# A change to a kernel

A Trainium2 kernel in raw Bass. Each change is traced through the code before it is run; then its result is given, and at the end why.

## The inputs

From the reference program:

~~~python
D_MODEL = 1024
BATCH = 1
SEQ = 256
DEPTH = 2
N_A_LAYERS = DEPTH // 2
N_B_LAYERS = DEPTH - N_A_LAYERS
POOL_WINDOWS = (2, 4, 8, 16)
N_POOL_GROUPS = len(POOL_WINDOWS)
POOL_GROUP = D_MODEL // N_POOL_GROUPS
HEAD_DIM = 128
N_HEADS = D_MODEL // HEAD_DIM
MOBA_BLOCK = 256
MOBA_TOPK = 3
Q_CHUNK = 64
D_FF = ((8 * D_MODEL // 3 + 255) // 256) * 256
ROPE_THETA = 10000.0
EPS = 1e-6
N_SUBLAYERS = 3
N_MOD = 3 * N_SUBLAYERS
MACARON_WEIGHT = 0.5
DEPTH_2 = 1
CHUNK = 64
Q_BLOCK = 128
SSM_WIDTH = 1024
SSM_GROUP = 16
SSM_GROUPS = SSM_WIDTH // SSM_GROUP
SSM_STATE = 64
DT_MIN = 1e-3
DT_MAX = 1e-1
MLA_HEADS = 16
QK_NOPE = 64
QK_ROPE = 32
V_HEAD = 64
Q_LORA = 256
KV_LORA = 256
MLA_WIDTH = MLA_HEADS * V_HEAD
ROPE_BASE = 10000.0
IN_SPLITS = (SSM_WIDTH, SSM_WIDTH, Q_LORA, KV_LORA, QK_ROPE, MLA_WIDTH, D_MODEL, D_MODEL)
IN_WIDTH = sum(IN_SPLITS)
_drawn_inputs = setup_inputs
def setup_inputs(seed=0):
    out = dict(first_inputs(seed))
    for name, value in second_inputs(seed + 1).items():
        if name != "x":
            out[name + "_2"] = value
    return out
def setup_inputs(seed=0):
    import zlib
    import numpy as np
    out = dict(_drawn_inputs(seed))
    spreads = {}
    factors = {'kv_norm': 5.585,
     'k_norm': 8.0,
     'q_norm': 8.0,
     'b_ada_2': 5.838,
     'g_pre_2': 8.0,
     'ssm_log_dt_2': 31.88,
     'ssm_a_re_2': 64.0,
     'ssm_a_im_2': 24.328,
     'ssm_b_re_2': 36.48,
     'ssm_b_im_2': 36.208,
     'ssm_c_re_2': 35.024,
     'ssm_c_im_2': 37.456,
     'b_glu_2': 64.0,
     'g_q_norm_2': 8.0,
     'g_kv_norm_2': 8.0,
     'g_post_2': 64.0}
    for name, (base, spread) in spreads.items():
        noise = np.random.default_rng([zlib.crc32(name.encode()), seed]).standard_normal(out[name].shape)
        drawn = base * np.exp(spread * noise) if base else spread * noise
        out[name] = __import__('jax').numpy.asarray(drawn.astype(out[name].dtype))
    for name, factor in factors.items():
        out[name] = (out[name] * factor).astype(out[name].dtype)
    return out
~~~

## The kernel

This version passes the check below. Parts that the changes do not touch are left out, as marked.

~~~python
from contextlib import ExitStack
import numpy as np
import concourse.bass as bass
from concourse import mybir
F32 = mybir.dt.float32
F32R = mybir.dt.float32r
I32 = mybir.dt.int32
ALU = mybir.AluOpType
ACT = mybir.ActivationFunctionType
AX = mybir.AxisListType.X
P = 128
D = 1024
KT = D // P
T = 256
# ... lines 15 to 17 left out
HEADS_1, HEAD_DIM = 8, 128
HEADS_2, QK_2, V_2 = 16, 96, 64
# ... lines 20 to 23 left out
UNIT, N_UNITS = {}, 0
for _name, _n in PHASES:
    UNIT[_name] = N_UNITS
# ... lines 27 to 32 left out
G_FIRST = [1, 1, 1, 0]
SEGMENTS = [[(5, "silu")], [(5, "silu")], [(5, "silu")], [(1, "silu"), (3, "c2"), (1, None)]]
G_FFN = [4, 16, 27, 38]
M_LAYER = [0, 88]
# ... lines 37 to 51 stand in the diff
        continue
    _from = TILE_UNITS.get(_name, (_name, 0, 1))
    for _k in range(_n):
        if _name == "att2+zm":
# ... lines 56 to 72 left out
CON, NC_ = {}, 0
# ... lines 74 to 84 left out
def att2_tile(g):
# ... lines 86 to 90 left out
def build_program(nc, stream, gstream, vecs_d, cons_d, mask2_d, band_d, xin, pos_d, ssm_b, ssm_c, out):
    with ExitStack() as ctx:
        def sb(name, shape, dt=F32):
            return ctx.enter_context(nc.sbuf_tensor(name, shape, dt))
        def sem(name):
            return ctx.enter_context(nc.semaphore(name))
# ... lines 97 to 100 left out
        x_hi = sb("x_hi", [P, KT, T], F32R)
        x_lo = sb("x_lo", [P, KT, T], F32R)
        a_hi = sb("a_hi", [P, KT, T], F32R)
        a_lo = sb("a_lo", [P, KT, T], F32R)
# ... lines 105 to 110 left out
        chunk_t = sb("chunk_t", [P, 2, 32, NCH])
        ssm_s = sb("ssm_s", [P, 20, 32])
        coef = sb("coef", [P, 9, 32])
# ... lines 114 to 119 stand in the diff
        def region_at(col, shape):
            v = arena[:, col:col + int(np.prod(shape))]
            names = "abcd"[:len(shape)]
            kw = {names[i]: shape[i] for i in range(1, len(shape))}
            return v.rearrange(f"p ({' '.join(names)}) -> p {' '.join(names)}", **kw) if kw else v
        def region(kb, shape):
            return region_at(kb * 256, shape)
# ... lines 127 to 131 left out
        kT = region(40, [HEADS_1, T])
        v1 = region(48, [2, D])
        t_buf = region(56, [KT, T])
        qT = region(64, [HEADS_1, T])
        t_kv = region(64, [KT, T])
# ... lines 137 to 143 stand in the diff
        v2 = region(40, [2, D])
        ym, zm = region(8, [KT, 2, T])[:, :, 0], region(8, [KT, 2, T])[:, :, 1]
        lat_raw, lat_sq, lat_n = region(64, [4, T]), region(68, [4, T]), region(72, [4, T])
# ... lines 147 to 150 left out
        ws2 = [(region(48, [4, T]), region(52, [2, 384])), (region(56, [4, T]), region(60, [2, 384]))]
# ... lines 152 to 162 left out
        o_raw = region(8, [KT, T])
        acc4 = ctx.enter_context(nc.psum_tensor("acc4", [P, 4, 512], F32))
        tiles = ctx.enter_context(nc.psum_tensor("tiles", [P, 2, 512], F32))
# ... lines 166 to 171 stand in the diff
        used = sem("used")
        g_landed = [sem(f"g_landed{i}") for i in range(2)]
        g_step = sem("g_step")
        g_done = sem("g_done")
        g_red = sem("g_red")
        vec_in, con_in, x_in, pos_in = sem("vec_in"), sem("con_in"), sem("x_in"), sem("pos_in")
        y_bank = sem("y_bank")
        band_in, pz_done = sem("band_in"), sem("pz_done")
        one_in, den_done = sem("one_in"), sem("den_done")
        b_in, c_in, mask_in, out_st = sem("b_in"), sem("c_in"), sem("mask_in"), sem("out_st")
        freed = {"d": sem("freed_d"), "a": sem("freed_a")}
        part_done = sem("part_done")
        x_upd = sem("x_upd")
        sq_done, nrm_done, rt_done = sem("sq_done"), sem("nrm_done"), sem("rt_done")
        t_done, xh_done, xl_done = sem("t_done"), sem("xh_done"), sem("xl_done")
        silu_done, hh_done, h_done = sem("silu_done"), sem("hh_done"), sem("h_done")
        dve_s, act_s, pool_s = sem("dve_s"), sem("act_s"), sem("pool_s")
        csilu_done, ang_done, sin_done = sem("csilu_done"), sem("ang_done"), sem("sin_done")
        hcos_done = sem("hcos_done")
# ... lines 191 to 196 stand in the diff
        lsq_done, lsum_done, lrt_done = sem("lsq_done"), sem("lsum_done"), sem("lrt_done")
        krot_done, kr_done, kb_done = sem("krot_done"), sem("kr_done"), sem("kb_done")
        qrot_done, qrope_done = sem("qrot_done"), sem("qrope_done")
        base_done = sem("base_done")
        tab_done, cc_done = sem("tab_done"), sem("cc_done")
        bu_done, bu_free, zz_done, y_done = sem("bu_done"), sem("bu_free"), sem("zz_done"), sem("y_done")
        yp_done, gel_done, gv_done = sem("yp_done"), sem("gel_done"), sem("gv_done")
        zm_done = sem("zm_done")
        vs_done, zp_done = sem("vs_done"), sem("zp_done")
        fin_done = sem("fin_done")
        done_sem = {"used": used, "part": part_done}
        def wait_tile(eng, o):
            which, n = FINISHED[o]
            eng.wait_ge(done_sem[which], n)
        def wait_freed(eng, o):
            who, n = freed_count(o)
            eng.wait_ge(freed[who], n)
        def vec(name, a=0, n=1):
            return vecs[:, VEC[name] + a:VEC[name] + a + n]
        def con(name, n):
            return cons[:, CON[name]:CON[name] + n]
        ident, ones = con("ident", P), con("ones", P)
        cos1, sin1 = con("cos1", T), con("sin1", T)
# ... lines 220 to 227 left out
        def load_unit(sp, u, slot, i=0):
# ... lines 229 to 231 left out
        def split_hi(act, u, i=0):
            act.wait_ge(landed[u % LAND], i * (16 * 12 // LAND) + 16 * (u // LAND + 1))
            if u >= RING:
                act.wait_ge(used, i * 12 + (u - RING + 1))
            nc.scalar.copy(w_hi[:, u % RING], land[:, u % LAND]).then_inc(hi_done, 1)
        def split_lo(dve, u, i=0):
            dve.wait_ge(hi_done, i * 12 + (u + 1))
            nc.vector.tensor_tensor(w_lo[:, u % RING], land[:, u % LAND], w_hi[:, u % RING].bitcast(F32),
                                    ALU.subtract).then_inc(lo_done, 1)
        def products(pe, outs, pairs, start=True, stop=True, **kw):
            last = None
            for n, (lh, ll, rh, rl) in enumerate(pairs):
                first, end = start and n == 0, stop and n == len(pairs) - 1
                nc.tensor.matmul(outs, lh, rh, start=first, stop=False, **kw)
                nc.tensor.matmul(outs, lh, rl, start=False, stop=False, **kw)
                last = nc.tensor.matmul(outs, ll, rh, start=False, stop=end, **kw)
            return last
        def w_tile(u, a, n):
            return w_hi[:, u % RING, a:a + n], w_lo[:, u % RING, a:a + n]
        block = ctx.enter_context(nc.Block())
        @block.sync
        def _(sp):
# ... lines 254 to 268 left out
            sp.dma_start(cons[:, n_first:], cons_d[:, n_first:]).then_inc(con_in, 16)
            for k in range(LAND):
                load_unit(sp, k, k)
            sp.dma_start(pos_i[64:96].bitcast(I32), pos_d).then_inc(pos_in, 16)
            sp.dma_start(band, band_d).then_inc(band_in, 16)
            for f in range(4):
# ... lines 275 to 294 left out
                    units("pool", 2)
                elif f == 1:
                    units("kv", 16)
# ... lines 298 to 304 stand in the diff
            sp.wait_ge(al_done, 4)
            sp.wait_ge(kb_done, 1)
            sp.dma_start(c_raw, ssm_c).then_inc(c_in, 16)
            units("zm", 8)
            units("glm", 6)
            wait_tile(sp, att2_tile(7))
            sp.dma_start(b_sb, ssm_b).then_inc(b_in, 16)
            for u in range(UNIT["glm"] + 6, N_UNITS):
                load_unit(sp, u, u % LAND)
            for k in range(KT):
                sp.wait_ge(fin_done, k + 1)
                sp.dma_start(out[:, k], x[:, k]).then_inc(out_st, 16)
            sp.wait_ge(out_st, 16 * KT)
        @block.tensor
        def _(pe):
# ... lines 320 to 332 left out
            def column_unit(u, o, hi, lo, split_sem=None, before=0, n_out=P):
                wait_bank(pe, o)
                pe.wait_ge(lo_done, u + 1)
                for k in range(KT):
                    if split_sem is not None:
                        pe.wait_ge(split_sem, before + k + 1)
                    pair = (*w_tile(u, k * n_out, n_out), hi[:, k], lo[:, k])
                    m = products(pe, tiles[0:n_out, o % 2, 0:T], [pair], start=(k == 0), stop=(k == KT - 1))
                m.then_inc(used, 1)
            def first_units(u, outs, hi, lo, before, one_bank=False):
                for c in range(2):
                    pe.wait_ge(lo_done, u + c + 1)
                    for k in range(KT):
# ... lines 346 to 348 left out
                        nc.tensor.matmul(outs[c], lh, hi[:, k], start=(k == 0 and not (c and one_bank)), stop=False,
                                         skip_group_check=True)
# ... lines 351 to 358 left out
            def first_columns(u, o, before):
                wait_bank(pe, o)
                wait_bank(pe, o + 1)
                first_units(u, [tiles[:, o % 2, 0:T], tiles[:, (o + 1) % 2, 0:T]], x_hi, x_lo, before)
# ... lines 363 to 436 left out
                nc.tensor.matmul(nrm[:], con("rot1", P), rope_kn, start=True, stop=True).then_inc(hrot_done, 1)
            def head_steps(n0, h):
                if h in (5, 7, 9, 11):
                    head_rot(n0 + (h - 5) // 2)
                if h in (2, 4, 6, 8):
                    head_sum(n0 + h // 2 - 1)
            rot2 = cons[0:QK_2, CON["rot2"]:CON["rot2"] + QK_2]
            def attention(n0, groups, tile, qq, kk, vv, parts, vdim, ws, ready, beside=None):
# ... lines 445 to 493 left out
            for q in range(2):
# ... lines 495 to 504 left out
                m.then_inc(used, 1)
# ... lines 506 to 525 left out
            for k in range(KT):
                u = UNIT["kv"] + 8 + k
                pe.wait_ge(lo_done, u + 1)
                for tt in range(2):
                    rows = (x_hi[:, k, tt * P:(tt + 1) * P], x_lo[:, k, tt * P:(tt + 1) * P])
                    for c in range(2):
                        m = products(pe, acc4[:, 2 * tt + c], [(*rows, *w_tile(u, c * 512, 512))], start=(k == 0),
                                     stop=(k == KT - 1))
                m.then_inc(used, 1)
# ... lines 535 to 554 stand in the diff
            first_columns(UNIT["lat"], TILE["lat"], KT * 7)
            for n in range(2, 4):
                column_unit(UNIT["lat"] + n, TILE["lat"] + n, x_hi, x_lo)
# ... lines 558 to 566 left out
            wait_freed(pe, TILE["kr"])
# ... lines 568 to 571 left out
            for n in range(4):
                u = UNIT["qup"] + n
                pe.wait_ge(lo_done, u + 1)
                if n == 0:
                    pe.wait_ge(al_done, 4)
                for pair in range(2):
# ... lines 578 to 583 left out
                    m.then_inc(used if pair else part_done, 1)
            for n in range(4):
                u = UNIT["kvup"] + n
                pe.wait_ge(lo_done, u + 1)
# ... lines 588 to 602 left out
                m.then_inc(used, 1)
                for g in (2 * n, 2 * n + 1):
                    wait_freed(pe, TILE["qup"] + g)
                    if g >= 2:
# ... lines 607 to 613 stand in the diff
                if s == 0:
                    pe.wait_ge(b_in, 16)
                if s >= 2:
# ... lines 617 to 661 left out
        def _(act):
            chain = [0]
            def link(ins):
                chain[0] += 1
                ins.then_inc(act_s, 1)
                act.wait_ge(act_s, chain[0])
            def split(name, a, b):
                for n in range(a, b):
                    split_hi(act, UNIT[name] + n)
            def squares(n, ready, last_unit=None, beside=None):
                nc.scalar.activation(eps_root, con("eps", 1), ACT.Sqrt)
                for k in range(KT):
                    ready(k)
                    nc.scalar.square(t_buf[:, k], x[:, k]).then_inc(sq_done, 1)
                    if beside is not None and k < KT - 1:
                        split_hi(act, beside + k)
                act.wait_ge(nrm_done, n + 1)
                nc.scalar.activation(rx, nrm[:, 0:T], ACT.Sqrt, bias=con("eps", 1), scale=1.0 / D).then_inc(rt_done, 1)
                if last_unit is not None:
                    split_hi(act, last_unit)
                if beside is not None:
                    split_hi(act, beside + KT - 1)
# ... lines 684 to 686 left out
            def norm_hi_tile(stage, k, t, hi):
                act.wait_ge(t_done, KT * stage + k + 1)
                nc.scalar.activation(hi[:, k], t[:, k], ACT.Identity,
                                     bias=coef[:, stage, 8 + k:9 + k]).then_inc(xh_done, 1)
# ... lines 691 to 718 left out
            def head_root(n):
                act.wait_ge(hs_done, n + 1)
                if n:
                    act.wait_ge(kn_done, n)
                nc.scalar.activation(rh[:], nrm[:], ACT.Sqrt, bias=con("eps", 1),
                                     scale=1.0 / HEAD_DIM).then_inc(hrt_done, 1)
            def head_steps(n0, h, o0, heads):
                if h < HEADS_1 and h % 2:
                    wait_freed(act, o0 + h)
                    head_square(n0 + h // 2, heads[:, h - 1:h + 1])
                if h in (2, 4, 6, 8):
                    head_root(n0 + h // 2 - 1)
            def evacuate(o, src, dst, func=ACT.Copy, **kw):
                wait_tile(act, o)
                nc.scalar.activation(dst, src, func, **kw).then_inc(freed["a"], 1)
            def tile_of(name, n):
                return tiles[:, (TILE[name] + n) % 2, 0:T]
            def exps(n, g, ws, scale):
                sm, pt = ws[g % 2]
                act.wait_ge(mx_done, n + 1)
                for r in range(4):
                    nc.scalar.activation(sm[:, r], sm[:, r], ACT.Exp, bias=att_s[:, g % 2, 4 + r:5 + r], scale=scale,
                                         accum_out=att_s[:, g % 2, 8 + r:9 + r]).then_inc(ex_done, 1)
            def probs_t(n, g, ws, tile):
                sm, pt = ws[g % 2]
                act.wait_ge(pt_done, n + 1)
                if g >= 2:
                    wait_tile(act, tile(g - 2))
                nc.scalar.copy(pt, acc4[:, 2:4, 0:384]).then_inc(pe_done, 1)
# ... lines 748 to 762 left out
            squares(1, lambda k: act.wait_ge(x_upd, k + 1))
            norm_hi(1)
            split_hi(act, UNIT["ffn1"] + 1)
            act.wait_ge(used, UNIT["pool"] + 1)
            for tt in range(2):
                nc.scalar.copy(pool_z[:, tt, 0:512], acc4[:, 2 * tt]).then_inc(pz_done, 1)
            act.wait_ge(used, UNIT["pool"] + 2)
            for tt in range(2):
                nc.scalar.copy(pool_z[:, tt, 512:D], acc4[:, 2 * tt + 1]).then_inc(pz_done, 1)
            split_hi(act, UNIT["ffn1"] + 2)
            squares(2, lambda k: wait_freed(act, TILE["pool"] + k))
# ... lines 774 to 776 left out
            squares(3, lambda k: act.wait_ge(x_upd, KT + k + 1), UNIT["kv"] + 3)
# ... lines 778 to 785 left out
            act.wait_ge(used, UNIT["ffn2"])
            nc.scalar.copy(v1[:, 0], acc4[:, 0:2].rearrange("p a b -> p (a b)")).then_inc(v_done, 1)
            ffn(2, 4)
# ... lines 789 to 815 stand in the diff
                for _ in range(n):
                    if next_unit[0] < N_UNITS:
                        split_hi(act, next_unit[0])
                        next_unit[0] += 1
            for n in range(4):
                evacuate(TILE["lat"] + n, tile_of("lat", n), lat_raw[:, n])
                ahead()
                wait_freed(act, TILE["lat"] + n)
                nc.scalar.square(lat_sq[:, n], lat_raw[:, n]).then_inc(lsq_done, 1)
            evacuate(TILE["kr"], tile_of("kr", 0)[0:QK_2], kr_buf[0:QK_2, 0])
# ... lines 826 to 828 left out
            for n in range(KT):
                evacuate(TILE["u"] + n, tile_of("u", n), uT[:, n])
                ahead()
                if n == 1:
                    act.wait_ge(lsum_done, 1)
                    nc.scalar.activation(rh[:], nrm[:], ACT.Sqrt, bias=con("eps", 1),
                                         scale=1.0 / 256).then_inc(lrt_done, 1)
                if n == 3:
                    for k in range(4):
                        act.wait_ge(af_done, k + 1)
                        nc.scalar.copy(a_hi[:, k], lat_n[:, k]).then_inc(ah_done, 1)
# ... lines 840 to 844 left out
            for n in range(4):
                for pair in range(2):
                    o = TILE["kvup"] + 3 * n + pair
                    h = 4 * n + 2 * pair
                    evacuate(o, tiles[0:64, o % 2].rearrange("p (h t) -> p h t", h=2), k2[0:64, h:h + 2])
# ... lines 850 to 864 stand in the diff
            nc.scalar.activation(zm, zm, ACT.Silu).then_inc(zm_done, 1)
            for n in range(KT):
                act.wait_ge(af_done, 4 + n + 1)
                nc.scalar.copy(a_hi[:, n], t_buf[:, n]).then_inc(ah_done, 1)
# ... lines 869 to 871 left out
            def gelu_hi(f):
                act.wait_ge(gel_done, f + 1)
                nc.scalar.copy(a_hi[:, f], gel[:, f]).then_inc(ah_done, 1)
# ... lines 875 to 890 left out
            for n in range(KT):
                if n >= 2:
                    act.wait_ge(gv_done, n - 1)
                evacuate(TILE["glu"] + 2 * n, tile_of("glu", 2 * n), sig_t[:, n % 2], ACT.Sigmoid,
                         bias=vec("b_glu", 8 + n))
# ... lines 896 to 913 left out
        def _(dve):
# ... lines 915 to 917 left out
            def link(ins):
                chain[0] += 1
                ins.then_inc(dve_s, 1)
                dve.wait_ge(dve_s, chain[0])
# ... lines 922 to 951 left out
                link(V.tensor_tensor(coef[:, stage, 24:32], mods[:, col:col + 8], vec("bias", col, 8), ALU.add))
# ... lines 953 to 960 left out
                link(V.tensor_tensor(coef[:, stage, 24:32], mods[:, sc:sc + 8], vec("bias", sc, 8), ALU.add))
                link(V.scalar_tensor_tensor(out=coef[:, stage, 0:8], in0=coef[:, stage, 24:32], scalar=1.0,
                                            in1=vec(gname, g0, 8), op0=ALU.add, op1=ALU.mult))
                link(V.tensor_tensor(coef[:, stage, 8:16], mods[:, sh:sh + 8], vec("bias", sh, 8), ALU.add))
# ... lines 965 to 981 left out
            def update(k, src, stage, signal):
                V.scalar_tensor_tensor(out=x[:, k], in0=src, scalar=coef[:, stage, 16 + k:17 + k], in1=x[:, k],
                                       op0=ALU.mult, op1=ALU.add).then_inc(signal, 1)
            def ffn(f, stage, pre, gate_col, ahead_units, next_stage):
# ... lines 986 to 1008 left out
                hidden(f, 21, 0, 0)
                for u in ahead_units[:2]:
                    split_lo(dve, u)
# ... lines 1012 to 1018 stand in the diff
                norm_coef(next_stage)
                split_lo(dve, ahead_units[2])
            dve.wait_ge(csilu_done, 1)
            dve.wait_ge(vec_in, 16)
            for b in range(G_PRE):
                g_block(b)
                if b == 1:
                    dve.wait_ge(den_done, 1)
                    V.reciprocal(ssm_s[:, 12], ssm_s[:, 12]).then_inc(den_done, 1)
# ... lines 1028 to 1035 left out
            def split(units):
                for u in units:
                    split_lo(dve, u)
# ... lines 1039 to 1065 left out
            def head_rope(n, raw):
# ... lines 1067 to 1071 left out
                dve.wait_ge(hcos_done, n + 1)
                V.tensor_tensor(raw, rope_t[:, 0], rope_t[:, 1], ALU.add).then_inc(rope_done, 1)
            def head_steps(n0, h, heads, weight):
                if h in (5, 7, 9, 11):
                    n = (h - 5) // 2
                    head_rope(n0 + n, heads[:, 2 * n:2 * n + 2])
                if h in (3, 5, 7, 9):
                    n = (h - 3) // 2
                    head_norm(n0 + n, heads[:, 2 * n:2 * n + 2], weight)
# ... lines 1081 to 1090 left out
                    norm_lo(4, h - 9, t_kv, a_hi, a_lo)
            norm_lo(4, KT - 1, t_kv, a_hi, a_lo)
            dve.wait_ge(used, UNIT["ffn2"])
            V.tensor_copy(v1[:, 1], acc4[:, 2:4].rearrange("p a b -> p (a b)")).then_inc(v_done, 1)
# ... lines 1095 to 1101 stand in the diff
                V.tensor_tensor(sm.rearrange("p (h q) t -> p h (q t)", h=2), acc4[:, 0:2],
                                con("mask", 2 * T).unsqueeze(1).to_broadcast([P, 2, 2 * T]),
                                ALU.add).then_inc(sm_done, 1)
                dve.wait_ge(sm_done, n + 1)
                link(V.tensor_reduce(att_s[:, g % 2, 0:4], sm, AX, ALU.max))
                V.tensor_scalar(att_s[:, g % 2, 4:8], att_s[:, g % 2, 0:4], -scale, None, ALU.mult).then_inc(mx_done, 1)
            def normalise(n, g, ws):
                sm, pt = ws[g % 2]
                dve.wait_ge(ex_done, 4 * (n + 1))
                link(V.reciprocal(att_s[:, g % 2, 12:16], att_s[:, g % 2, 8:12]))
# ... lines 1112 to 1151 stand in the diff
                for _ in range(n):
                    if next_unit[0] < N_UNITS:
                        split_lo(dve, next_unit[0])
                        next_unit[0] += 1
            def a_part(k, src, ah, signal):
                dve.wait_ge(ah_done, ah)
                V.tensor_tensor(a_lo[:, k], src, a_hi[:, k].bitcast(F32), ALU.subtract).then_inc(signal, 1)
# ... lines 1159 to 1163 left out
            for n in range(KT):
# ... lines 1165 to 1173 left out
                if n == 4:
# ... lines 1175 to 1178 left out
                    V.tensor_tensor(kr_buf[R, 1], kr_buf[R, 1], kr_buf[R, 2], ALU.add).then_inc(kr_done, 1)
                    dve.wait_ge(af_done, 4)
                    for k in range(4):
# ... lines 1182 to 1188 stand in the diff
                    dve.wait_ge(qrope_done, g)
                dve.wait_ge(qrot_done, g + 1)
                V.tensor_tensor(rope_t[0:QK_2, 0], pair, c2, ALU.mult)
                rotated = acc4[0:QK_2, 2 + g % 2].rearrange("p (h t) -> p h t", h=2)
                link(V.tensor_tensor(rope_t[0:QK_2, 1], rotated, s2, ALU.mult))
# ... lines 1194 to 1213 stand in the diff
            wait_freed(dve, att2_tile(7))
            dve.wait_ge(zm_done, 1)
            for n in range(KT):
                V.tensor_tensor(t_buf[:, n], ym[:, n], zm[:, n], ALU.mult).then_inc(af_done, 1)
            dve.wait_ge(af_done, 4 + KT)
            def ssm_step(s):
# ... lines 1220 to 1231 left out
                V.tensor_tensor(v[:, 0], v[:, 0], m0, ALU.add).then_inc(bu_free, 1)
# ... lines 1233 to 1295 left out
            link(V.tensor_tensor(coef[:, 8, 24:32], mods[:, 176:184], vec("bias", 176, 8), ALU.add))
# ... lines 1297 to 1307 left out
        def _(pool):
            chain = [0]
            G = nc.gpsimd
            def link(ins):
                chain[0] += 1
                ins.then_inc(pool_s, 1)
                pool.wait_ge(pool_s, chain[0])
# ... lines 1315 to 1383 left out
            link(G.tensor_scalar(theta[R], tmp_a[R], con("invf", 1)[R], None, ALU.mult))
            reduce_angle(theta[R], ang[R, 1], ang[R, 0], tmp_a[R], tmp_b[R], pos_i[R])
            link(G.memset(rope2[0:64, 0], 1.0))
# ... lines 1387 to 1399 stand in the diff
            for half in (slice(0, 16), slice(16, 32)):
                fr, fi = (ssm_s[:, n, half].unsqueeze(2).to_broadcast([P, 16, 32]) for n in (13, 14))
                tmp = rh[:].rearrange("p (a b) -> p a b", b=32)
# ... lines 1403 to 1435 left out
def columns(w):
    k, n = w.shape
    return w.reshape(k // P, P, n // P, P).transpose(2, 1, 0, 3).reshape(n // P, P, -1)
# ... lines 1439 to 1450 left out
def constants():
    c = np.zeros((P, NC_), np.float32)
    put = lambda name, a: c.__setitem__((slice(0, a.shape[0]), slice(CON[name], CON[name] + a.shape[1])), a)
    put("ident", np.eye(P, dtype=np.float32))
    put("ones", np.ones((P, P), np.float32))
    for name, first, half in (("rot1", 0, 64), ("rot2", 64, 16)):
# ... lines 1457 to 1462 left out
    inv = (10000.0 ** (-np.arange(0, HEAD_DIM, 2, dtype=np.float32) / HEAD_DIM)).astype(np.float32)
    ang = (inv[:, None] * pos[None, :]).astype(np.float32)
    put("cos1", np.tile(np.cos(ang), (2, 1)).astype(np.float32))
# ... lines 1466 to 1472 stand in the diff
    for g, w in enumerate(POOL_W):
        mean = (1.0 / np.minimum(t + 1, w)).astype(np.float32)
        for part, (first, cols) in enumerate(((0, slice(0, BAND)), (P, slice(P, T)))):
# ... lines 1476 to 1482 left out
def kernel(**inp):
# ... lines 1484 to 1487 left out
    parts = [
        ffn_units(a["ffn_w_in"][0, 0], a["ffn_w_out"][0, 0]),
        a["pool_w"][0].reshape(2, 2, 2, P, 256).transpose(0, 3, 1, 2, 4).reshape(2, P, WIDTH),
# ... lines 1491 to 1497 stand in the diff
        columns(w_in2[:, 0:1024]),
        padded(a["w_q_up_2"][0].reshape(2, P, 4, 384).transpose(2, 1, 0, 3).reshape(4, P, -1)),
        a["w_kv_up_2"][0].reshape(2, P, 4, 512).transpose(2, 1, 0, 3).reshape(4, P, -1),
# ... lines 1501 to 1513 left out
    bias = np.concatenate([a["ada_b"][0], a["kv_ada_b"], a["ada_b"][1], a["b_ada_2"][0]])
# ... lines 1515 to 1531 left out
    arrays = {
        "stream": stream, "gstream": gstream, "vecs": vecs, "cons": cons, "mask2": mask2, "band": band,
        "x_t": a["x"][0].T.reshape(KT, P, T).transpose(1, 0, 2),
        "pos": np.tile(a["positions_2"], (32, 1)).astype(np.int32), "ssm_b": ssm_b, "ssm_c": ssm_c,
# ... lines 1536 to 1544 left out
~~~

## The check

Each version is built for the chip and then run in the instruction-level simulator with its race detector on. The run must end, and the outputs must be finite and agree with the reference within bounds. A version can fail by a data race, a semaphore race, a deadlock, NaN or inf, wrong values, a read of memory that it has not written, or a refusal by the build. The simulator fills memory that was never written with NaN and refuses most reads of bytes that still belong to an earlier tile.

## Change 1, to the kernel above

~~~diff
--- before.py
+++ after.py
@@ -37,15 +37,14 @@
 M_KV, M_2 = 72, 160
 N_MOD = 184
 TILES = [("ffn0", 22, "d"), ("pool", 8, "d"), ("ffn1", 22, "d"), ("k", 8, "a"), ("ffn2", 22, "d"),
-         ("q", 8, "a"), ("att1", 4, "d"), ("o", 8, "d"), ("ffn3", 22, "d"), ("lat", 4, "a"), ("kr", 1, "a"),
+         ("ffn3", 22, "d"), ("lat", 4, "a"), ("kr", 1, "a"),
          ("u", 8, "a"), ("qup", 8, "a"), ("kvup", 12, "a"), ("att2+zm", 16, "x"), ("glm", 8, "a"),
          ("brm", 8, "d"), ("zs", 8, "a"), ("gls", 8, "a"), ("glu", 16, "y"), ("brs", 8, "d"), ("out", 8, "a")]
 TILE, OWNER = {}, []
 for _name, _n, _who in TILES:
     TILE[_name] = len(OWNER)
     OWNER += {"x": ["d", "a"], "y": ["a", "d"]}.get(_who, [_who] * 2) * (_n // 2) + [_who] * (_n % 2)
-TILE_UNITS = {"pool": None, "k": ("kv", 0, 1), "qup": ("qup", 0, 2), "kvup": ("kvup", 0, 3),
-              "att1": None}
+TILE_UNITS = {"pool": None, "k": ("kv", 0, 1), "qup": ("qup", 0, 2), "kvup": ("kvup", 0, 3)}
 FINISHED, _parts = {}, 0
 for _name, _n, _who in TILES:
     if _name.startswith("ffn"):
@@ -114,6 +113,8 @@
         csil = sb("csil", [P, KT])
         eps_root = sb("eps_root", [P, 1])[:]
         att_s = sb("att_s", [P, 2, 16])
+        q_r = sb("q_r", [P, 3, 2 * HEADS_1])
+        att1_s = sb("att1_s", [P, 4, 2, 4])
         ssm_m1 = sb("ssm_m1", [P, 4, T])
         rope_tab = sb("rope_tab", [P, 4, T])
         arena = sb("arena", [P, 20480])
@@ -137,7 +138,8 @@
         band = region(44, [4, BAND + P])
         pool_z = region(64, [2, D])
         rope_sq, rope_kn, rope_t = region(56, [2, T]), region(58, [2, T]), region(60, [2, 2, T])
-        ws1 = [(region(72, [4, T]), region(76, [2, 384])), (region(32, [4, T]), region(36, [2, 384]))]
+        sm1, pt1 = region(72, [4, 3 * P]), region(32, [2, 3 * P])
+        q_sq, q_cos, q_sin = region(56, [4, T]), region(60, [2, T]), region(62, [2, T])
         uT = region(0, [KT, T])
         q2 = region(8, [HEADS_2, T])
         k2 = region(24, [HEADS_2, T])
@@ -166,6 +168,7 @@
         nrm = ctx.enter_context(nc.psum_tensor("nrm", [P, 512], F32))
         mods = ctx.enter_context(nc.psum_tensor("mods", [P, 512], F32))
         yT = [acc4[:, n // 2, (n % 2) * T:(n % 2 + 1) * T] for n in range(KT)]
+        qacc = [acc4[:, h % 4, (h // 4) * T:(h // 4 + 1) * T] for h in range(HEADS_1)]
         landed = [sem(f"landed{i}") for i in range(LAND)]
         hi_done = sem("hi_done")
         lo_done = sem("lo_done")
@@ -191,6 +194,11 @@
         hread_done, v_done = sem("hread_done"), sem("v_done")
         hsq_done, hs_done, hrt_done = sem("hsq_done"), sem("hs_done"), sem("hrt_done")
         kn_done, hrot_done, rope_done = sem("kn_done"), sem("hrot_done"), sem("rope_done")
+        q_out, q_sqd, q_rotd, q_cosd = sem("q_out"), sem("q_sqd"), sem("q_rotd"), sem("q_cosd")
+        q_sind, q_roped, q_sums, q_roots, q_scales = (sem("q_sind"), sem("q_roped"), sem("q_sums"), sem("q_roots"),
+                                                      sem("q_scales"))
+        sc1_done, masked1, shift1, exp1 = sem("sc1_done"), sem("masked1"), sem("shift1"), sem("exp1")
+        prob1, probT1, probc1, av1, av1_lo = sem("prob1"), sem("probT1"), sem("probc1"), sem("av1"), sem("av1_lo")
         s_done, sm_done, mx_done, ex_done = sem("s_done"), sem("sm_done"), sem("mx_done"), sem("ex_done")
         pn_done, pt_done, pe_done = sem("pn_done"), sem("pt_done"), sem("pe_done")
         af_done, ah_done, al_done = sem("af_done"), sem("ah_done"), sem("al_done")
@@ -298,7 +306,7 @@
                 elif f == 2:
                     units("q", 8)
                     units("o", 8)
-            wait_freed(sp, TILE["att1"] + 3)
+            sp.wait_ge(masked1, HEADS_1)
             sp.dma_start(con("mask", 2 * T), mask2_d).then_inc(mask_in, 16)
             for name, n in PHASES[8:13]:
                 units(name, n)
@@ -535,20 +543,85 @@
                 head_steps(0, 8 + k)
             ffn(2, 4, a_hi, a_lo)
             sum_squares(4)
-            first_columns(UNIT["q"], TILE["q"], KT * 5)
-            for h in range(HEADS_1):
+            def q_unit(h):
+                u = UNIT["q"] + h
+                if h >= 4:
+                    pe.wait_ge(q_sind, h - 3)
+                pe.wait_ge(lo_done, u + 1)
+                m = products(pe, qacc[h], [(*w_tile(u, k * P, P), x_hi[:, k], x_lo[:, k]) for k in range(KT)])
+                m.then_inc(used, 1)
+            def q_rot(h):
+                pe.wait_ge(q_out, h + 1)
+                pe.wait_ge(q_sqd, h + 1)
+                nc.tensor.matmul(qacc[h], con("rot1", P), qT[:, h], start=True, stop=True).then_inc(q_rotd, 1)
+            def q_sum(half):
+                pe.wait_ge(q_sqd, 4 * half + 4)
+                for h in range(4):
+                    for qt in range(2):
+                        c = 3 * P + 8 * half + 2 * h + qt
+                        m = nc.tensor.matmul(nrm[:, c:c + 1], q_sq[:, h, qt * P:(qt + 1) * P], ones[:, 0:1], start=True,
+                                             stop=True)
+                m.then_inc(q_sums, 1)
+            def scores1(h):
                 if h >= 2:
-                    column_unit(UNIT["q"] + h, TILE["q"] + h, x_hi, x_lo)
-                head_steps(4, h)
-            head_steps(4, 8)
-            head_steps(4, 9)
-            head_steps(4, 11)
-            attention(0, 4, lambda g: TILE["att1"] + g, qT, kT, v1, P, P, ws1,
-                      lambda g: pe.wait_ge(rope_done, 4 + g + 1))
-            for n in range(KT):
-                if n == 0:
-                    wait_freed(pe, TILE["att1"] + 3)
-                column_unit(UNIT["o"] + n, TILE["o"] + n, a_hi, a_lo)
+                    pe.wait_ge(masked1, h - 1)
+                pe.wait_ge(q_roped, h + 1)
+                nc.tensor.matmul(tiles[:, h % 2, 0:P], qT[:, h, 0:P], kT[:, h, 0:P], start=True, stop=True)
+                nc.tensor.matmul(tiles[:, h % 2, P:3 * P], qT[:, h, P:T], kT[:, h], start=True,
+                                 stop=True).then_inc(sc1_done, 1)
+            def turn1(h):
+                pe.wait_ge(prob1, 2 * (h + 1))
+                if h:
+                    pe.wait_ge(probc1, h)
+                for c in range(3):
+                    m = nc.tensor.transpose(nrm[:, c * P:(c + 1) * P], sm1[:, h % 4, c * P:(c + 1) * P], ident)
+                m.then_inc(probT1, 1)
+            def values1(h):
+                pe.wait_ge(probc1, h + 1)
+                if h:
+                    pe.wait_ge(av1_lo, h)
+                nc.tensor.matmul(mods[:, 0:T], v1[:, 0, h * P:(h + 1) * P], pt1[:, h % 2, 0:T], start=True, stop=False)
+                nc.tensor.matmul(mods[:, P:T], v1[:, 1, h * P:(h + 1) * P], pt1[:, h % 2, T:3 * P], start=False,
+                                 stop=True).then_inc(av1, 1)
+            def o_rows(h):
+                u = UNIT["o"] + h
+                if h == 0:
+                    pe.wait_ge(q_sind, HEADS_1)
+                pe.wait_ge(lo_done, u + 1)
+                pe.wait_ge(av1_lo, h + 1)
+                for n in range(KT):
+                    m = products(pe, yT[n], [(*w_tile(u, n * P, P), a_hi[:, h], a_lo[:, h])],
+                                 start=(h == 0 and n % 2 == 0), stop=(h == HEADS_1 - 1), skip_group_check=True)
+                    if h == HEADS_1 - 1 and n % 2 and n < KT - 1:
+                        m.then_inc(y_bank, 1)
+                m.then_inc(used, 1)
+            first_units(UNIT["q"], qacc[0:2], x_hi, x_lo, KT * 5)
+            q_rot(0)
+            for h in range(2, 5):
+                q_unit(h)
+                q_rot(h - 1)
+            q_sum(0)
+            scores1(0)
+            q_unit(5)
+            q_rot(4)
+            scores1(1)
+            q_unit(6)
+            q_rot(5)
+            q_unit(7)
+            q_rot(6)
+            turn1(0)
+            scores1(2)
+            q_rot(7)
+            pe.wait_ge(probc1, 1)
+            q_sum(1)
+            values1(0)
+            for h in range(1, HEADS_1):
+                turn1(h) if h > 1 else (pe.wait_ge(q_roots, 2), turn1(h))
+                if h + 2 < HEADS_1:
+                    scores1(h + 2)
+                o_rows(h - 1)
+                values1(h)
+            o_rows(HEADS_1 - 1)
             sum_squares(5)
             ffn(3, 6)
             sum_squares(6)
@@ -607,7 +680,7 @@
                         pe.wait_ge(qrope_done, g - 1)
                     nc.tensor.matmul(acc4[0:QK_2, 2 + g % 2], rot2, q2[0:QK_2, 2 * g:2 * g + 2], start=True,
                                      stop=True).then_inc(qrot_done, 1)
-            attention(4, 8, att2_tile, q2, k2, v2, QK_2, V_2, ws2, lambda g: (
+            attention(0, 8, att2_tile, q2, k2, v2, QK_2, V_2, ws2, lambda g: (
                 pe.wait_ge(qrope_done, g + 1), pe.wait_ge(kb_done, 1), wait_freed(pe, TILE["kvup"] + 11)),
                 lambda g: column_unit(UNIT["zm"] + g, zm_tile(g), x_hi, x_lo))
             def ssm_b_step(s):
@@ -789,27 +862,53 @@
             split("q", 0, 3)
             squares(4, lambda k: act.wait_ge(x_upd, 2 * KT + k + 1), UNIT["q"] + 3)
             norm_hi(5)
+            def q_evacuate(h):
+                act.wait_ge(used, UNIT["q"] + h + 1)
+                nc.scalar.activation(qT[:, h], qacc[h], ACT.Identity, scale=vec("q_norm")).then_inc(q_out, 1)
+                if h == 4:
+                    act.wait_ge(q_sums, 1)
+                nc.scalar.square(q_sq[:, h % 4], qacc[h]).then_inc(q_sqd, 1)
+            def q_root(half):
+                act.wait_ge(q_sums, half + 1)
+                c = 3 * P + 8 * half
+                nc.scalar.activation(q_r[:, 0, 8 * half:8 * half + 8], nrm[:, c:c + 8], ACT.Sqrt, bias=con("eps", 1),
+                                     scale=1.0 / HEAD_DIM).then_inc(q_roots, 1)
+            def exp_head(h):
+                act.wait_ge(shift1, h + 1)
+                for qt, cols in ((0, slice(0, P)), (1, slice(P, 3 * P))):
+                    nc.scalar.activation(sm1[:, h % 4, cols], sm1[:, h % 4, cols], ACT.Exp,
+                                         bias=att1_s[:, 1, h % 2, qt:qt + 1], scale=q_r[:, 1, 2 * h + qt:2 * h + qt + 1],
+                                         accum_out=att1_s[:, 2, h % 2, qt:qt + 1]).then_inc(exp1, 1)
+            def probs_head(h):
+                act.wait_ge(probT1, h + 1)
+                if h >= 2:
+                    act.wait_ge(av1, h - 1)
+                nc.scalar.copy(pt1[:, h % 2], nrm[:, 0:3 * P]).then_inc(probc1, 1)
+            def out_hi(h):
+                act.wait_ge(av1, h + 1)
+                nc.scalar.copy(a_hi[:, h], mods[:, 0:T]).then_inc(ah_done, 1)
             for h in range(HEADS_1):
-                evacuate(TILE["q"] + h, tile_of("q", h), qT[:, h])
-                head_steps(4, h, TILE["q"], qT)
+                if h == 4:
+                    q_root(0)
+                q_evacuate(h)
                 split_hi(act, UNIT["q"] + h + 4)
-            head_root(7)
-            def att_hi(g):
-                wait_tile(act, TILE["att1"] + g)
-                nc.scalar.copy(a_hi[:, 2 * g:2 * g + 2],
-                               tiles[:, (TILE["att1"] + g) % 2].rearrange("p (h t) -> p h t", h=2)).then_inc(ah_done, 2)
-            exps(0, 0, ws1, HEAD_DIM ** -0.5)
-            exps(1, 1, ws1, HEAD_DIM ** -0.5)
-            for g in range(4):
-                probs_t(g, g, ws1, lambda g: TILE["att1"] + g)
-                att_hi(g)
-                if g + 2 < 4:
-                    exps(g + 2, g + 2, ws1, HEAD_DIM ** -0.5)
-            squares(5, lambda k: wait_freed(act, TILE["o"] + k), beside=UNIT["o"] + 4)
+                if h >= 5 and h < 7:
+                    exp_head(h - 5)
+            for h in range(HEADS_1):
+                if h == 1:
+                    q_root(1)
+                probs_head(h)
+                if h + 2 < HEADS_1:
+                    exp_head(h + 2)
+                out_hi(h)
+                if 1 <= h < 5:
+                    split_hi(act, UNIT["o"] + h + 3)
+            split("ffn3", 0, 3)
+            squares(5, lambda k: act.wait_ge(x_upd, 3 * KT + k + 1), UNIT["ffn3"] + 3)
             norm_hi(6)
             ffn(3, 4)
             split("lat", 0, 3)
-            squares(6, lambda k: act.wait_ge(x_upd, 3 * KT + k + 1), UNIT["lat"] + 3)
+            squares(6, lambda k: act.wait_ge(x_upd, 4 * KT + k + 1), UNIT["lat"] + 3)
             norm_hi(7)
             next_unit = [UNIT["lat"] + 4]
             def ahead(n=1):
@@ -850,15 +949,15 @@
                 o = TILE["kvup"] + 3 * n + 2
                 evacuate(o, tiles[:, o % 2].rearrange("p (t c) -> p t c", t=2), v2[:, :, 256 * n:256 * (n + 1)])
                 ahead()
-            exps(4, 0, ws2, QK_2 ** -0.5)
-            exps(5, 1, ws2, QK_2 ** -0.5)
+            exps(0, 0, ws2, QK_2 ** -0.5)
+            exps(1, 1, ws2, QK_2 ** -0.5)
             for g in range(8):
-                probs_t(4 + g, g, ws2, att2_tile)
+                probs_t(g, g, ws2, att2_tile)
                 if g:
                     evacuate(zm_tile(g - 1), tiles[:, zm_tile(g - 1) % 2, 0:T], zm[:, g - 1])
                     ahead()
                 if g + 2 < 8:
-                    exps(6 + g, g + 2, ws2, QK_2 ** -0.5)
+                    exps(g + 2, g + 2, ws2, QK_2 ** -0.5)
             evacuate(zm_tile(7), tiles[:, zm_tile(7) % 2, 0:T], zm[:, 7])
             ahead()
             wait_freed(act, zm_tile(7))
@@ -1012,7 +1111,7 @@
                 gate_coef(stage, gate_col, 0.5)
                 for k in range(KT):
                     if k < KT - 2:
-                        dve.wait_ge(y_bank, 3 * f + k // 2 + 1)
+                        dve.wait_ge(y_bank, 3 * f + (3 if f == 3 else 0) + k // 2 + 1)
                     else:
                         dve.wait_ge(used, base + 66)
                     update(k, yT[k], stage, x_upd)
@@ -1095,7 +1194,7 @@
             ffn(2, 4, 4, 104, rng("q", 0, 3), 5)
             def scores_max(n, g, ws):
                 sm, pt = ws[g % 2]
-                scale = HEAD_DIM ** -0.5 if n < 4 else QK_2 ** -0.5
+                scale = QK_2 ** -0.5
                 dve.wait_ge(s_done, n + 1)
                 if g >= 2:
                     dve.wait_ge(pt_done, n - 1)
@@ -1112,40 +1211,77 @@
                 for r in range(4):
                     V.tensor_scalar(sm[:, r], sm[:, r], att_s[:, g % 2, 12 + r:13 + r], None,
                                     ALU.mult).then_inc(pn_done, 1)
-            def att_lo(g):
-                dve.wait_ge(ah_done, 2 * g + 2)
-                heads = tiles[:, (TILE["att1"] + g) % 2].rearrange("p (h t) -> p h t", h=2)
-                V.tensor_tensor(a_lo[:, 2 * g:2 * g + 2], heads,
-                                a_hi[:, 2 * g:2 * g + 2].bitcast(F32), ALU.subtract).then_inc(freed["d"], 1)
+            def q_rope(h):
+                dve.wait_ge(q_rotd, h + 1)
+                V.tensor_tensor(q_sin[:, h % 2], qacc[h], sin1, ALU.mult).then_inc(q_sind, 1)
+                dve.wait_ge(q_sind, h + 1)
+                dve.wait_ge(q_cosd, h + 1)
+                V.tensor_tensor(qT[:, h], q_cos[:, h % 2], q_sin[:, h % 2], ALU.add).then_inc(q_roped, 1)
+            def q_scale(half):
+                cols = slice(8 * half, 8 * half + 8)
+                dve.wait_ge(q_roots, half + 1)
+                link(V.reciprocal(q_r[:, 0, cols], q_r[:, 0, cols]))
+                V.tensor_scalar(q_r[:, 1, cols], q_r[:, 0, cols], HEAD_DIM ** -0.5, None, ALU.mult)
+                link(V.tensor_scalar(q_r[:, 2, cols], q_r[:, 0, cols], -HEAD_DIM ** -0.5, None, ALU.mult))
+            def max_head(h):
+                dve.wait_ge(sc1_done, h + 1)
+                if h >= 4:
+                    dve.wait_ge(probT1, h - 3)
+                V.tensor_tensor(sm1[:, h % 4], tiles[:, h % 2, 0:3 * P], con("mask", 3 * P), ALU.add).then_inc(masked1, 1)
+                dve.wait_ge(masked1, h + 1)
+                V.tensor_reduce(att1_s[:, 0, h % 2, 0:1], sm1[:, h % 4, 0:P], AX, ALU.max)
+                link(V.tensor_reduce(att1_s[:, 0, h % 2, 1:2], sm1[:, h % 4, P:3 * P], AX, ALU.max))
+                V.tensor_tensor(att1_s[:, 1, h % 2, 0:2], att1_s[:, 0, h % 2, 0:2], q_r[:, 2, 2 * h:2 * h + 2],
+                                ALU.mult).then_inc(shift1, 1)
+            def normalise_head(h):
+                dve.wait_ge(exp1, 2 * (h + 1))
+                link(V.reciprocal(att1_s[:, 3, h % 2, 0:2], att1_s[:, 2, h % 2, 0:2]))
+                for qt, cols in ((0, slice(0, P)), (1, slice(P, 3 * P))):
+                    V.tensor_scalar(sm1[:, h % 4, cols], sm1[:, h % 4, cols], att1_s[:, 3, h % 2, qt:qt + 1], None,
+                                    ALU.mult).then_inc(prob1, 1)
+            def out_lo(h):
+                dve.wait_ge(ah_done, h + 1)
+                V.tensor_tensor(a_lo[:, h], mods[:, 0:T], a_hi[:, h].bitcast(F32), ALU.subtract).then_inc(av1_lo, 1)
             root(4)
             norm_t(5)
             split_lo(dve, UNIT["q"] + 3)
-            for h in range(HEADS_1):
-                head_steps(4, h, qT, vec("q_norm"))
-                if h < 4:
-                    split_lo(dve, UNIT["q"] + h + 4)
-            head_steps(4, 9, qT, vec("q_norm"))
-            head_steps(4, 11, qT, vec("q_norm"))
-            scores_max(0, 0, ws1)
-            scores_max(1, 1, ws1)
-            normalise(0, 0, ws1)
-            for g in range(4):
-                if g + 1 < 4:
-                    normalise(g + 1, g + 1, ws1)
-                if g + 2 < 4:
-                    scores_max(g + 2, g + 2, ws1)
-                att_lo(g)
-                split_lo(dve, UNIT["o"] + g)
             gate_coef(5, 128, 1.0)
             norm_coef(6)
+            for h in range(HEADS_1):
+                if h:
+                    q_rope(h - 1)
+                split_lo(dve, UNIT["q"] + h + 4)
+                if h == 5:
+                    q_scale(0)
+                    max_head(0)
+                if h == 6:
+                    max_head(1)
+                    normalise_head(0)
+            normalise_head(1)
+            for h in range(HEADS_1):
+                if h + 2 < HEADS_1:
+                    if h == 2:
+                        q_scale(1)
+                    max_head(h + 2)
+                if h == 0:
+                    q_rope(7)
+                if h + 2 < HEADS_1:
+                    normalise_head(h + 2)
+                out_lo(h)
+                if 1 <= h < 5:
+                    split_lo(dve, UNIT["o"] + h + 3)
+            for c in range(2):
+                split_lo(dve, UNIT["ffn3"] + c)
             for k in range(KT):
-                wait_tile(dve, TILE["o"] + k)
-                update(k, tiles[:, k % 2, 0:T], 5, freed["d"])
-                if k < KT - 1:
-                    split_lo(dve, UNIT["o"] + 4 + k)
+                if k < KT - 2:
+                    dve.wait_ge(y_bank, 9 + k // 2 + 1)
+                else:
+                    dve.wait_ge(used, UNIT["o"] + HEADS_1)
+                update(k, yT[k], 5, x_upd)
+            split_lo(dve, UNIT["ffn3"] + 2)
             root(5)
             norm_t(6)
-            split_lo(dve, UNIT["o"] + 4 + KT - 1)
+            split_lo(dve, UNIT["ffn3"] + 3)
             ffn(3, 6, 4, 152, rng("lat", 0, 3), 7)
             next_unit = [UNIT["lat"] + 4]
             def ahead(n=1):
@@ -1182,7 +1318,7 @@
                         a_part(k, lat_n[:, k], 8 + k + 1, al_done)
             for n in range(4):
                 ahead()
-            def q_rope(g):
+            def q2_rope(g):
                 pair = q2[0:QK_2, 2 * g:2 * g + 2]
                 c2, s2 = (rope2[:, n].unsqueeze(1).to_broadcast([QK_2, 2, T]) for n in range(2))
                 if g:
@@ -1194,20 +1330,20 @@
                 V.tensor_tensor(pair, rope_t[0:QK_2, 0], rope_t[0:QK_2, 1], ALU.add).then_inc(qrope_done, 1)
             for n in range(4):
                 ahead()
-                q_rope(2 * n)
-                q_rope(2 * n + 1)
+                q2_rope(2 * n)
+                q2_rope(2 * n + 1)
             def att2_out(g):
                 wait_tile(dve, att2_tile(g))
                 V.tensor_copy(ym[:, g], tiles[:, att2_tile(g) % 2, 0:T]).then_inc(freed["d"], 1)
             dve.wait_ge(mask_in, 16)
-            scores_max(4, 0, ws2)
-            scores_max(5, 1, ws2)
-            normalise(4, 0, ws2)
+            scores_max(0, 0, ws2)
+            scores_max(1, 1, ws2)
+            normalise(0, 0, ws2)
             for g in range(8):
                 if g + 1 < 8:
-                    normalise(5 + g, g + 1, ws2)
+                    normalise(g + 1, g + 1, ws2)
                 if g + 2 < 8:
-                    scores_max(6 + g, g + 2, ws2)
+                    scores_max(g + 2, g + 2, ws2)
                 att2_out(g)
                 if g:
                     ahead()
@@ -1387,13 +1523,19 @@
             link(G.memset(rope2[0:64, 1], 0.0))
             G.tensor_copy(tmp_b[R], tmp_a[R]).then_inc(ang_done, 1)
             pool.wait_ge(ang_done, 3)
-            for n in range(8):
+            for n in range(4):
                 pool.wait_ge(kn_done, n + 1)
                 if n:
                     pool.wait_ge(rope_done, n)
                 G.tensor_tensor(rope_t[:, 0], rope_kn, cos1.unsqueeze(1).to_broadcast([P, 2, T]),
                                 ALU.mult).then_inc(hcos_done, 1)
-            pool.wait_ge(hcos_done, 8)
+            for h in range(HEADS_1):
+                pool.wait_ge(q_out, h + 1)
+                if h >= 2:
+                    pool.wait_ge(q_roped, h - 1)
+                G.tensor_tensor(q_cos[:, h % 2], qT[:, h], cos1, ALU.mult).then_inc(q_cosd, 1)
+            pool.wait_ge(hcos_done, 4)
+            pool.wait_ge(q_cosd, HEADS_1)
             pool.wait_ge(kr_done, 1)
             G.tensor_copy(k2[64:96], kr_buf[64:96, 1].unsqueeze(1).to_broadcast([32, HEADS_2, T])).then_inc(kb_done, 1)
             pool.wait_ge(c_in, 16)
@@ -1466,7 +1608,8 @@
     put("sin1", np.tile(np.sin(ang), (2, 1)).astype(np.float32))
     q = np.arange(P)[:, None, None] + P * np.arange(2)[None, :, None]
     k = np.arange(T)[None, None, :]
-    put("mask", np.where(k <= q, 0.0, -1e30).astype(np.float32).reshape(P, 2 * T))
+    causal = np.where(k <= q, 0.0, -1e30).astype(np.float32)
+    put("mask", np.concatenate([causal[:, 0, 0:P], causal[:, 1]], axis=1))
     mask2 = np.where(k // 64 <= q // 64, 0.0, -1e30).astype(np.float32).reshape(P, 2 * T)
     rows, t = np.arange(P)[:, None], np.arange(T)[None, :]
     band = np.zeros((P, 4, BAND + P), np.float32)
@@ -1491,7 +1634,7 @@
         ffn_units(a["ffn_w_in"][0, 1], a["ffn_w_out"][0, 1]),
         columns(a["w_kv"][:, :D]), a["w_kv"][:, D:].reshape(KT, P, D),
         ffn_units(a["ffn_w_in"][1, 0], a["ffn_w_out"][1, 0]),
-        columns(a["w_q"][0]), columns(a["w_o"][0]),
+        columns(a["w_q"][0]), a["w_o"][0].reshape(KT, P, D),
         ffn_units(a["ffn_w_in"][1, 1], a["ffn_w_out"][1, 1]),
         columns(w_in2[:, 2048:2560]),
         padded(np.pad(w_in2[:, 2560:2592], ((0, 0), (64, 0))).reshape(KT, P, QK_2).transpose(1, 0, 2).reshape(1, P, -1)),
~~~

### Trace

1. Hunks in order.
   - The TILES table drops q, att1 and o (20 tiles).
   - New SBUF: `q_r` and `att1_s`. Arena views: `sm1` (72..77), `pt1` (32..34), `q_sq` (56..59), `q_cos` (60..61), `q_sin` (62..63). `qacc` is a view of `acc4`.
   - Eighteen semaphores are added. The SP mask reload waits on `masked1`.
   - PE gets new q, score, transpose, value and o loops, using `tiles`, `nrm`, `mods` and `acc4`. ACT, DVE and Pool get matching loops.
   - `y_bank` and `x_upd` counts move. Attention 2 is renumbered from 0.
   - The mask is packed into 384 columns. `w_o` is laid out by rows.

2. Tile numbering. Twenty tiles go, so bank parity of ffn3 and later is kept (start 102 becomes 82). The old increments on `freed` for q ("a", 8), att1 ("d", 4) and o ("d", 8) all leave with their table entries. `FINISHED` construction is partly left out. The removed att1 entry matches the removed attention call, and remaining entries keep their producers. Counts agree.

3. `y_bank` and `x_upd`. Each ffn gives 3 bank increments, so 9 stand after ffn2. `o_rows(7)` adds three at n=1,3,5, giving 12. DVE waits 10, 11, 12 for o, and ffn3 waits `9 + 3 + k // 2 + 1`, which is 13..15. `x_upd` is 24 after ffn2 and 32 after o. `squares(5)` waits 25..32 and `squares(6)` 33..40. All exact.

4. `qacc` banks. Heads h and h+4 share bank h%4. Could PE write head 4 while bank 0 is read? `q_unit(4)` waits `q_sind >= 1`, incremented by DVE's read of `qacc[0]`. That follows `q_rotd` 1, which followed `q_out` 1 and `q_sqd` 1. The start flag clears only bits there, and head 0 is finished. Head 7 waits `q_sind` 4. No bank overlap.

5. Opening order. PE runs units 0 and 1, rot 0, unit 2, rot 1, unit 3, rot 2, unit 4, rot 3, `q_sum(0)`. ACT at h=4 first runs `q_root(0)`, needing `q_sums` 1, which needs `q_sqd` 4 and unit 4. Does unit 4 need later ACT work? Its high part was split after `q_evacuate(0)`, and DVE splits the low part at h=0. DVE at h=4 waits `q_rotd` 4, which PE reaches before `q_sum(0)`. No cycle.

6. Middle. PE: scores 0, unit 5, rot 4, scores 1, unit 6, rot 5, unit 7, rot 6, `turn1(0)`. DVE h=5 does rope 4, a split, scale 0 and max 0. At h=6 it does rope 5, max 1 and normalise 0. ACT runs exp 0 at h=5 and exp 1 at h=6. `turn1(0)` needs `prob1` 2, so only normalise 0. Then scores 2 needs `masked1` 1 and `q_roped` 3, both present. DVE's `max_head(2)` gets `sc1_done` 3, then `q_rope(7)` follows `q_rot(7)`. It advances.

7. Steady loop, h=1. PE waits `q_roots` 2. ACT reaches `q_root(1)` after `out_hi(0)`, needing `av1` 1 from `values1(0)`, already issued before the loop. `scores1(3)` follows, then `o_rows(0)` needs `av1_lo` 1 and `q_sind` 8. DVE's `out_lo(0)` needs only `ah_done` 1. At h=2 `q_scale(1)` precedes `max_head(4)`, the first user of the second half. At h=7, `turn1(7)` needs `prob1` 16, from `normalise_head(7)` at DVE h=5. No deadlock.

8. `nrm`. Do transposes destroy the sums? They write 0:384, and sums sit at 384..399. The Trainium skill (PSUM) says the first-matmul flag clears bits rather than data. `q_sum(1)` waits `probc1` 1, so ACT is not reading the bank. `turn1(1)` waits `q_roots` 2. Closed.

9. `mods` holds modulation columns, and `values1` overwrites 0:256. Does a later reader need them? Gate 5 (128..135) and `norm_coef(6)` now come before the head loop. Later printed reads are 152 for ffn3's gate, 160 and up, and 176..183. `G_FFN` is [4,16,27,38]. Block 4 after the first norm's 16 columns gives four columns a block, so ffn3's block 38 begins at column 152. Those columns are written after attention. The reduction matmul and its start flag are left out; printed lines show no lost column. `values1(h)` waits `av1_lo` h, after ACT then DVE have read the bank.

10. Small buffers. `sm1[h % 4]` reuse waits `probT1 >= h-3`. `pt1[h % 2]` waits `av1 >= h-1`. `att1_s` parity: `max_head(3)` follows `normalise_head(1)`, which waited for exp 1, and exp 3 follows its reciprocal. `q_cos[h % 2]` waits `q_roped >= h-1`. `q_sq[0]` for head 4 waits `q_sums` 1. Rewriting `qT[h]` follows `q_rotd` and `q_cosd`. `q_sq` over `t_buf` begins only after unit 0 consumed x_lo. `squares(5)` starts after x updates, far past the q ropes.

11. Arithmetic. The squares use unscaled q while `qT` takes `q_norm` before rotation; the root is per query, so it commutes into exp's scale. The shift is minus max times the same factor. Packed chunks are (q0,k0), (q1,k0), (q1,k1): `pt1` 0:256 meets v block 0, and 256:384 meets block 1 onto queries 128..255. The omitted (q0,k1) is wholly masked. The initial `start` over 0:T makes the second matmul add. `w_o.reshape(KT,P,D)` gives row block h, with output block n at n*P, as `o_rows` expects.

12. `o_rows` groups. In bank 0, `yT[0]` starts at h=0 and clears the bank; `yT[1]` finds clear bits and overwrites. Both then accumulate, as the PSUM page permits for disjoint columns.

13. Weights. ACT splits q+4..q+11, then o+4..o+7 at h=1..4, after `out_hi(h)`, when `o_rows(h-1)` has already been issued. A four-slot ring fits; RING itself is left out. ffn3 gets four units, DVE's third after updates, as ACT's fourth comes in `squares`. All are in sequence. SP waits `masked1` 8 before reloading the mask, so no read is crossed.

14. Legality. Each DVE operation has at most one PSUM tensor input; Pool touches only SBUF; score output is 384 columns in one bank. Growth is 320 bytes, and attention 2 waits now count from 0 consistently.

15. Weighing: no fault is found in printed lines. The riskiest access is `values1` over `mods`, closed by the early `gate_coef(5, 128, 1.0)` and `norm_coef(6)` and by ffn3's blocks starting at 152. The hidden reduction flags and group checks remain the doubt. A pass is forecast.

Verdict before the run: it passes the check (chance of passing: 77 in 100).

### Result

The version passed the check. It also gave the right result on a Trainium2 chip.

## Why change 1 passed

A near version deadlocked:

~~~text
DeadlockException: Deadlock detected!
simulate(): machine quiescent with 39 timeline(s) still parked — deadlock:
  core 0 I-11186: parked on SemWait { wait: SyncWait { sync_type: semaphore, id: 104, ant_name: Some("hi_done"), wait_mode: sem_ge_imm, wait_value: Some(229), wait_reg: None }, receive_overhead_ns: 7 }
  core 0 I-13035: parked on SemWait { wait: SyncWait { sync_type: semaphore, id: 185, ant_name: Some("kr_done"), wait_mode: sem_ge_imm, wait_value: Some(1), wait_reg: None }, receive_overhead_ns: 35 }
[cut]
~~~

From that version to this one:

~~~diff
--- before.py
+++ after.py
@@ -902,6 +902,6 @@
                     exp_head(h + 2)
                 out_hi(h)
-                if h < 4:
-                    split_hi(act, UNIT["o"] + h + 4)
+                if 1 <= h < 5:
+                    split_hi(act, UNIT["o"] + h + 3)
             split("ffn3", 0, 3)
             squares(5, lambda k: act.wait_ge(x_upd, 3 * KT + k + 1), UNIT["ffn3"] + 3)
@@ -1266,9 +1266,9 @@
                 if h == 0:
                     q_rope(7)
-                if h < 4:
-                    split_lo(dve, UNIT["o"] + h + 4)
                 if h + 2 < HEADS_1:
                     normalise_head(h + 2)
                 out_lo(h)
+                if 1 <= h < 5:
+                    split_lo(dve, UNIT["o"] + h + 3)
             for c in range(2):
                 split_lo(dve, UNIT["ffn3"] + c)
~~~

The tight place is the `w_hi`/`w_lo` ring against the new head pipeline. `split_hi` for a unit waits for `used` to reach `u - RING + 1`. RING is not printed; the splits of `h + 4` after head h need at least 4, and a stop at o+4 excludes more, since a deeper ring would ask only for q units already used. So the split of o+4 needs `o_rows(0)` finished.

PE issues `o_rows(0)` in its trip h=1, after `turn1(1)`, which follows `pe.wait_ge(q_roots, 2)`. ACT supplies that root at its own h=1.

In this version ACT splits under `if 1 <= h < 5:` with `h + 3`, after `out_hi(h)`. `out_hi(h)` waits for `values1(h)`, which PE issues after `o_rows(h-1)`, exactly the release the split needs.

The near version split o+4 at h=0. ACT then waited for `o_rows(0)` before `q_root(1)`, and PE waited for `q_roots` 2: a cycle. Its message shows `hi_done` 229. With 66+2+66+16+66+8 = 224 units before o, that is the high split of unit 228, o+4, so the parked wait is DVE's `split_lo`, then ahead of `normalise_head(2)`. `kr_done` 1 is likely Pool's wait, downstream. ACT's and PE's own parked lines are not in the part shown. The rule comes from the code: in-order queues plus these waits.

The trace in hindsight. The forecast was right. Steps 7 and 13 decided it: step 7 places `q_root(1)` before `turn1(1)`, and step 13 places each split "when `o_rows(h-1)` has already been issued". Step 7's "`out_lo(0)` needs only `ah_done` 1" holds for its own wait, though DVE's queue also puts `normalise_head(2)` with `exp1` 6 before it; ACT issues that in h=0, so it closes.

Step 13 took the ring depth as four with RING left out. Step 9 inferred four modulation columns a block and left the reduction flags open; step 2 rested on unprinted `FINISHED` lines. The pass and the right chip result show no fault from these in the tested run, without confirming the inferred values.

To carry over. When a head loop is pipelined over a weight ring, trace each prefetch split to the matmul that frees its slot, and check that nothing that matmul's queue waits for stands behind the split on the splitting engine.
